# A change to a kernel

A Trainium2 kernel in Tile. Each change is traced through the code before it is run; then its result is given, and at the end why.

## The inputs

From the reference program:

~~~python
D_MODEL = 1024
BATCH = 1
SEQ = 512
DEPTH = 2
SB_HEADS = 4
SB_HEAD_DIM = 128
SB_WIDTH = SB_HEADS * SB_HEAD_DIM
SB_BLOCK = 128
SSM_D_INNER = 3 * D_MODEL // 2
SSM_HEAD_DIM = 64
SSM_HEADS = SSM_D_INNER // SSM_HEAD_DIM
SSM_GROUPS = 8
SSM_STATE = 128
SSM_CONV = 4
SSM_CHUNK = 128
SSM_CONV_DIM = SSM_D_INNER + 2 * SSM_GROUPS * SSM_STATE
FFN_HIDDEN = 2816
NORM_EPS = 1e-6
DT_MIN = 1e-3
DT_MAX = 1e-1
IN_WIDTH = 3 * SB_WIDTH + SSM_D_INNER + SSM_CONV_DIM + SSM_HEADS + 2 * D_MODEL
IN_SPLITS = (
    SB_WIDTH,
    2 * SB_WIDTH,
    3 * SB_WIDTH,
    3 * SB_WIDTH + SSM_D_INNER,
    3 * SB_WIDTH + SSM_D_INNER + SSM_CONV_DIM,
    3 * SB_WIDTH + SSM_D_INNER + SSM_CONV_DIM + SSM_HEADS,
    3 * SB_WIDTH + SSM_D_INNER + SSM_CONV_DIM + SSM_HEADS + D_MODEL,
)
kernel_name = "hybrid_stickbreaking_mamba2_macaron"
_drawn_inputs = setup_inputs
def setup_inputs(seed: int = 0) -> dict:
    key = jax.random.key(seed)
    ks = jax.random.split(key, 24)
    def dense(k, shape, fan_in):
        return jax.random.normal(k, shape, jnp.float32) * (fan_in ** -0.5)
    def gain(k, width):
        return 1.0 + 0.02 * jax.random.normal(k, (DEPTH, width), jnp.float32)
    dt = jnp.exp(jax.random.uniform(ks[8], (DEPTH, SSM_HEADS), jnp.float32,
                                    minval=math.log(DT_MIN), maxval=math.log(DT_MAX)))
    dt_bias = dt + jnp.log(-jnp.expm1(-dt))
    a_log = jnp.log(jax.random.uniform(ks[9], (DEPTH, SSM_HEADS), jnp.float32, minval=1.0, maxval=16.0))
    return {
        "x": jax.random.normal(ks[0], (BATCH, SEQ, D_MODEL), jnp.float32),
        "ffn1_norm": gain(ks[1], D_MODEL),
        "ffn1_w_up": dense(ks[2], (DEPTH, D_MODEL, 2 * FFN_HIDDEN), D_MODEL),
        "ffn1_w_down": dense(ks[3], (DEPTH, FFN_HIDDEN, D_MODEL), FFN_HIDDEN),
        "mix_norm": gain(ks[4], D_MODEL),
        "w_in": dense(ks[5], (DEPTH, D_MODEL, IN_WIDTH), D_MODEL),
        "conv_w": dense(ks[6], (DEPTH, SSM_CONV, SSM_CONV_DIM), SSM_CONV),
        "conv_b": 0.02 * jax.random.normal(ks[7], (DEPTH, SSM_CONV_DIM), jnp.float32),
        "dt_bias": dt_bias,
        "a_log": a_log,
        "d_skip": 1.0 + 0.02 * jax.random.normal(ks[10], (DEPTH, SSM_HEADS), jnp.float32),
        "ssm_norm": gain(ks[11], SSM_D_INNER),
        "w_branch_sb": dense(ks[12], (DEPTH, SB_WIDTH, D_MODEL), SB_WIDTH),
        "w_branch_ssm": dense(ks[13], (DEPTH, SSM_D_INNER, D_MODEL), SSM_D_INNER),
        "w_out": dense(ks[14], (DEPTH, D_MODEL, D_MODEL), D_MODEL),
        "ffn2_norm": gain(ks[15], D_MODEL),
        "ffn2_w_up": dense(ks[16], (DEPTH, D_MODEL, 2 * FFN_HIDDEN), D_MODEL),
        "ffn2_w_down": dense(ks[17], (DEPTH, FFN_HIDDEN, D_MODEL), FFN_HIDDEN),
        "final_norm": 1.0 + 0.02 * jax.random.normal(ks[18], (D_MODEL,), jnp.float32),
    }
def setup_inputs(seed=0):
    import zlib
    import numpy as np
    out = dict(_drawn_inputs(seed))
    spreads = {}
    factors = {'ffn1_norm': 4.034,
     'conv_b': 2.958,
     'd_skip': 7.104,
     'ssm_norm': 4.299,
     'ffn2_norm': 5.583,
     'final_norm': 2.906}
    for name, (base, spread) in spreads.items():
        noise = np.random.default_rng([zlib.crc32(name.encode()), seed]).standard_normal(out[name].shape)
        drawn = base * np.exp(spread * noise) if base else spread * noise
        out[name] = __import__('jax').numpy.asarray(drawn.astype(out[name].dtype))
    for name, factor in factors.items():
        out[name] = (out[name] * factor).astype(out[name].dtype)
    return out
~~~

## The kernel

This version passes the check below. Parts that the changes do not touch are left out, as marked.

~~~python
from contextlib import ExitStack
from functools import partial
import concourse.bass as bass
import concourse.tile as tile
from concourse import mybir
from concourse.masks import make_identity
F32 = mybir.dt.float32
F32R = mybir.dt.float32r
I32 = mybir.dt.int32
AF = mybir.ActivationFunctionType
ALU = mybir.AluOpType
PSUM = bass.MemoryType.PSUM
DRAM = bass.MemoryType.DRAM
ENGINES = {mybir.EngineType.SP, mybir.EngineType.PE, mybir.EngineType.Activation, mybir.EngineType.DVE, mybir.EngineType.Pool}
P = 128
SEQ = 512
NT = SEQ // P
DM = 1024
KB = DM // P
DEPTH = 2
SBH = 4
SBW = SBH * P
DIN = 1536
GROUPS = 8
HPG = 3
HD = 64
GW = HPG * HD
HEADS = GROUPS * HPG
FFN = 2816
FB = FFN // P
SEVEN = ("11", "12", "s2", "s1", "s3", "s4", "22")
# ... lines 32 to 34 left out
OFF_Q, OFF_K, OFF_V = 0, SBW, 2 * SBW
OFF_Z = 3 * SBW
OFF_X = OFF_Z + DIN
OFF_B = OFF_X + DIN
OFF_C = OFF_B + GROUPS * P
OFF_DT = OFF_C + GROUPS * P
OFF_GS = OFF_DT + HEADS
OFF_GM = OFF_GS + DM
G_FFN1, G_MIX, G_FFN2, G_FIN = 0, 8, 16, 24
G_SSM = 32
G_DTB = 44
G_ALOG = G_DTB + HEADS
G_D = G_ALOG + HEADS
# ... lines 48 to 54 stand in the diff
NCONV = (DIN // P + 2 * GROUPS) * TAPS
def group_steps():
    gates = iter([(t, m) for m in range(FRONT) for t in ("gs", "gm")])
    for p in range(GROUPS // 2):
# ... lines 59 to 68 left out
def conv_at(kind, i):
    if kind == "x":
        return OFF_X + i * P, i * TAPS
    at = (OFF_B, OFF_C)[kind == "c"] + i * P
    return at, (DIN // P + GROUPS * (kind == "c") + i) * TAPS
def ssm_rows():
    rows = []
    for p in range(GROUPS // 2):
        a, b = 2 * p * GW, (2 * p + 1) * GW
# ... lines 78 to 89 stand in the diff
    return {(0, 1): 6}.get((layer, f), 0)
def leading(layer, f):
    return [(layer, f, "pair", j, part) for j, parts in
            ((0, SEVEN[:2]), (2, SEVEN[:2]), (0, SEVEN[2:]), (2, SEVEN[2:])) for part in parts]
def unit_order(layer):
    def ffn(f):
        for s, (j0, j1) in enumerate(slices(layer, f)):
            start = j0
            if s == 0 and not pairs_from(layer, f):
                for key in leading(layer, f):
                    yield key, KB
                j0 = 4
            for j in range(j0, j1):
# ... lines 103 to 105 left out
                elif j % 2 == 0:
                    for part in SEVEN:
                        yield (layer, f, "pair", j, part), KB
# ... lines 109 to 117 stand in the diff
            for u in range(NT):
                yield (layer, "z", i, u), 2 * 2 * GW // P + (i == 0)
        else:
            yield (layer, kind, i), KB
    for m in MERGE_ORDER[:2]:
        yield (layer, "bsb", m), SBH
    for m in MERGE_ORDER[:AHEAD]:
        yield (layer, "bssm", m, 0), 6
    for i, m in enumerate(MERGE_ORDER):
# ... lines 127 to 134 stand in the diff
def all_units():
    table, off = {}, 0
    for layer in range(DEPTH):
        for key, n in unit_order(layer):
            table[key] = (off, n)
            if "pair" not in key or key[-1] in STORED:
                off += n * P * P
    return table, off
class Builder:
    LOOK = 2
    AHEAD = 4
    PITCH = 5
    ROOM = 3
    def __init__(self, ctx, tc, xT, wflat, par, taps, out):
        self.tc, self.nc = tc, tc.nc
        self.ctx = ctx
        self.xT, self.wflat, self.par, self.taps, self.out = xT, wflat, par, taps, out
        self.units, _ = all_units()
# ... lines 153 to 156 left out
        self.side = []
        self.xd = None
        self.now, self.burst, self.free, self.held = 0, -1, {}, 0
        self.sums, self.early, self.summed = {}, {}, 0
        for i, key in enumerate(self.keys):
            if key[2:] == ("gate", 0):
                first = i + 4
            if key[2:] == ("pair", 0, "11"):
                first = i - 4
# ... lines 166 to 173 left out
    def t(self, pool, shape, tag, dtype=F32, bufs=None):
        return pool.tile(list(shape), dtype, tag=tag, name=self.name(tag), bufs=bufs)
    def tables(self, logs):
        if logs and not self.logs:
            self.nc.scalar.preload_act_table_set("natural_log_exp_and_others")
        self.logs = logs
    def spawn(self, gen, wait=0, first=False):
        self.side.insert(0 if first else len(self.side), [gen, wait])
    def tick(self):
        self.now += 1
        for task in list(self.side):
            task[1] -= 1
            if task[1] <= 0:
                try:
                    task[1] = next(task[0])
                except StopIteration:
                    self.side.remove(task)
# ... lines 191 to 207 left out
        return self.t(self.mp, [P, SEQ], tag, bufs=self.ROOM)
# ... lines 209 to 215 left out
        key = self.keys[i]
# ... lines 217 to 223 left out
        for key in self.early.get(i, ()):
# ... lines 225 to 228 left out
        for part in {"s1": ("22",), "s3": ("11",), "s2": ("22", "11"), "s4": ("12",)}[key[-1]]:
# ... lines 230 to 233 left out
    def add(self, key):
        base = key[:-1]
# ... lines 236 to 243 left out
    def parts_of(self, key):
        if "pair" in key:
            at = 48 if key[-1] in ("11", "12", "s4") else 16
# ... lines 247 to 251 left out
        key = self.keys[i]
# ... lines 253 to 292 left out
        mm(ps, a[0], b[0], start=start, stop=False, **kw)
        mm(ps, a[1], b[0], start=False, stop=False, **kw)
        mm(ps, a[0], b[1], start=False, stop=stop, **kw)
    def dense(self, ps, w, rhs, k0, k1, start=True, stop=True, each=None, base=None):
# ... lines 297 to 303 left out
        ps = self.t(self.pmm, [P, SEQ], "mm")
        self.dense(ps, self.unit(*key), rhs, 0, self.units[key][1])
        return ps
    def project(self, *key, swap=False, aside=False):
        ps = self.t(self.pa, [P, SEQ], "pa") if aside else self.t(self.pmm, [P, SEQ], "mm")
        w, normed = self.unit(*key), self.normed
        if swap and not normed and self.scaled_blocks >= KB // 2:
            new = []
            each = self.swapped(new)
            for _ in range(len(self.hx)):
                next(each)
            self.dense(ps, w, self.h, 0, KB, each=each)
            self.h, self.normed = new, True
        else:
            self.dense(ps, w, self.h, 0, KB)
        return ps, normed
# ... lines 320 to 336 left out
        nc, half, m = self.nc, SEQ // 2, k + KB // 2
# ... lines 338 to 350 left out
        two = []
# ... lines 352 to 360 left out
    def open_norm(self, tiles, gain):
        self.tt, self.normed, self.scaled_blocks = tiles, False, 0
        self.spawn(self.scale_blocks(gain))
    def split(self, parts, src, scale=None):
        hi, lo = parts
        if scale is None:
            self.nc.scalar.copy(hi, src)
        else:
            self.nc.scalar.activation(hi, src, AF.Copy, scale=scale)
        yield 1
        if scale is None:
            self.nc.vector.tensor_tensor(lo, src, hi.bitcast(F32), op=ALU.subtract)
        else:
            self.nc.vector.scalar_tensor_tensor(lo, src, scale, hi.bitcast(F32), op0=ALU.mult, op1=ALU.subtract)
    def pair(self, pool, tags, shape=(P, SEQ)):
        return tuple(self.t(pool, shape, tag, F32R) for tag in tags)
# ... lines 377 to 393 left out
        for _ in raws:
            w.append(self.parts_of(self.keys[0]))
        ps = [self.t(self.pa, [P, SEQ], "pa") for _ in raws]
# ... lines 397 to 416 left out
    def consts(self):
# ... lines 418 to 429 left out
        with self.tc.tile_pool(name="cst_tmp", bufs=1, reuse_waits="tile") as tp:
# ... lines 431 to 446 left out
        nc.scalar.activation(hi, x, AF.Copy, scale=gain[:, m:m + 1])
# ... lines 448 to 463 left out
        two = [self.t(self.nrm, [P, SEQ], tag, F32R) for tag in ("rs", "sq")]
        nc.scalar.copy(two[0], self.acc)
        yield 2
        nc.vector.tensor_tensor(two[1], self.acc, two[0].bitcast(F32), op=ALU.subtract)
        yield gap
        ps = self.t(self.ptr, [P, SEQ], "pt")
        for part in two:
# ... lines 471 to 474 left out
        nc.scalar.activation(y, ps, AF.Ln, scale=-1.0 / DM, bias=self.eps)
        nc.scalar.activation(y, y, AF.Exp, scale=-0.5)
        nc.scalar.activation(v, ps, AF.Identity, scale=-1.0 / DM, bias=self.eps)
# ... lines 478 to 482 left out
    def scaled(self, r, ps, scale=None):
        nc = self.nc
        while self.rs is None:
            yield 1
        if scale is None:
            nc.vector.tensor_tensor(r, ps, self.rs, op=ALU.mult)
        else:
            nc.vector.scalar_tensor_tensor(r, ps, scale, self.rs, op0=ALU.mult, op1=ALU.mult)
# ... lines 491 to 498 left out
        self.gated[g.name] = True
# ... lines 500 to 506 left out
    def seven(self, base, fp, first, fourth, second, third):
        nc, half, n = self.nc, SEQ // 2, KB // 2
# ... lines 509 to 528 left out
        while None in self.diff:
# ... lines 530 to 546 left out
    def pair_of_blocks(self, base, fp, two):
        nc, half = self.nc, SEQ // 2
# ... lines 549 to 551 left out
        def activate(g, c, cols):
# ... lines 553 to 568 left out
            yield from self.split([t.rearrange("p (j t) -> p j t", j=2)[:, :, cols] for t in two], r)
        def normed_up(c):
            while self.rs is None:
                yield 1
            self.normed_half(nc.gpsimd, c, c, b)
            yield 3
# ... lines 575 to 596 stand in the diff
        self.nc.vector.scalar_tensor_tensor(x, pd, 0.5, x, op0=ALU.mult, op1=ALU.add)
        if last:
            yield from self.x_final(m, gain, 2 if self.tp is None else 3)
    def x_final(self, m, gain, gap=2):
        x = self.x[m]
        yield 1
        if gain is not None:
            yield from self.norm_split(m, gain)
            if self.tp is not None and m >= KB // 2:
# ... lines 606 to 617 left out
    def ending(self, base, act, n, fp):
        nc, half = self.nc, SEQ // 2
        blocks, units, squares, self.closing = OUT_ORDER[-3:], {}, {}, 0
        gain = self.pars[0][:, G_FIN:G_FIN + KB]
# ... lines 622 to 635 left out
        def finish(cols):
            ps = self.t(self.ptr, [P, SEQ], "pt")[:, :half]
            nc.tensor.matmul(ps, self.ones, self.acc[:, cols], start=True, stop=False)
            nc.tensor.matmul(ps, self.ones, squares[cols.start], start=False, stop=True)
            y = self.t(fp, [P, SEQ], "c", bufs=2)[:, :half]
            t, v = (self.t(fp, [P, SEQ], "a")[:, :half] for _ in range(2))
            nc.scalar.activation(y, ps, AF.Ln, scale=1.0 / DM, bias=self.eps)
            nc.scalar.activation(y, y, AF.Exp, scale=-0.5)
            nc.vector.tensor_scalar(v, ps, 1.0 / DM, EPS, op0=ALU.mult, op1=ALU.add)
            if not cols.start:
                yield 2
            nc.vector.tensor_tensor(t, y, v, op=ALU.mult)
            nc.vector.scalar_tensor_tensor(t, t, -0.5, y, op0=ALU.mult, op1=ALU.mult)
            nc.vector.scalar_tensor_tensor(y, t, 1.5, y, op0=ALU.add, op1=ALU.mult)
            for m in range(KB):
                if m in (2, 3) and not cols.start:
                    while self.closing < m - 1:
                        yield 1
                if m % 2 == 0 and (cols.start or m == 0):
                    yield 1
                r = self.xg[m][:, cols]
                if m in blocks:
                    nc.vector.scalar_tensor_tensor(r, self.x[m][:, cols], gain[:, m:m + 1], y,
                                                   op0=ALU.mult, op1=ALU.mult)
                else:
                    nc.vector.tensor_tensor(r, r, y, op=ALU.mult)
                (nc.scalar if m % 2 and cols.start else nc.sync).dma_start(self.out[m][:, cols], r)
        for m in blocks:
            self.xg[m] = self.t(self.hp, [P, SEQ], "hhi", F32R).bitcast(F32)
        for h in range(2):
            cols = slice(h * half, (h + 1) * half)
# ... lines 667 to 680 left out
        while half not in squares:
            self.tick()
        for _ in range(2):
# ... lines 684 to 686 left out
    def ffn(self, layer, f, gain, gain_next):
        tc = self.tc
        with tc.tile_pool(name=f"act{layer}{f}", bufs=8, reuse_waits="tile") as ap, \
                tc.tile_pool(name=f"ffn{layer}{f}", bufs=3, reuse_waits="tile") as fp:
# ... lines 691 to 749 left out
    def dt_stage(self, layer):
        nc, mp = self.nc, self.mp
        par = self.pars[layer]
# ... lines 753 to 761 left out
        nc.scalar.activation(u, u, AF.Exp, scale=-1.0)
# ... lines 763 to 792 left out
        self.cum_d = self.t(self.dr, [HEADS, SEQ], "cum_d")
# ... lines 794 to 796 left out
    def transposed(self, src, n=NT, aside=False):
        pt = self.t(self.pa, [P, SEQ], "pa") if aside else self.t(self.ptr, [P, SEQ], "pt")
        for c in range(n):
# ... lines 800 to 817 stand in the diff
        assert self.normed
        pitch = self.units[key + (0,)][1] * P // 2
        ps = []
        for u in range(NT):
            w = self.unit(*key, u)
            for c in range(NT):
                if u == 0:
                    ps.append(self.t(self.pmm, [P, SEQ], "mm")[:, :n])
                for k in range(2):
                    ks, cs = slice(k * pitch, k * pitch + n), slice(c * P, (c + 1) * P)
                    self.mm3(ps[c], [t[:, cs] for t in self.h[2 * u + k]], [t[:, ks] for t in w],
                             u + k == 0, u == NT - 1 and k == 1)
                    if n == SEQ or c % 2 == 0 or k == 0:
                        self.tick()
                if u == NT - 1:
                    self.spawn(done(c, ps[c]))
    def v_part(self, c, ps):
        two = self.pair(self.yt, ("yt", "yt"))
        yield from self.split(two, ps)
        self.v[c] = two
    def causal(self, ap, op):
        self.nc.gpsimd.affine_select(out=ap, in_=ap, pattern=[[1, P]], compare_op=op, fill=0.0,
                                     base=0, channel_multiplier=-1)
    def attention(self, h, parts):
        nc, mp = self.nc, self.mp
# ... lines 843 to 855 left out
        pzs, sps, ws, bufs, behind = {}, {}, {}, {}, {}
# ... lines 857 to 893 left out
        def weights(j):
# ... lines 895 to 902 left out
            for part in behind.get(j, ()):
                nc.tensor.matmul(pz[:, P:n], self.nones, part, start=False, stop=False, skip_group_check=True)
            for part in sps[j]:
                nc.tensor.matmul(pz[:, :n], self.ntri, part, start=False, stop=part is sps[j][1],
                                 skip_group_check=True)
            yield 1 if n < 300 else 2
            w = self.scratch[:, bufs[j], :n]
            nc.scalar.activation(w, pz[:, :n], AF.Exp)
# ... lines 911 to 916 stand in the diff
            ws[j] = two
        self.spawn(scores(3), first=True)
        yield 1
        self.spawn(scores(2), first=True)
        self.spawn(weights(3), first=True)
        self.spawn(weights(2), first=True)
        while 3 not in ws:
            yield 1
        self.spawn(scores(1), first=True)
        self.spawn(weights(1), first=True)
        while 2 not in ws:
            yield 1
        self.spawn(scores(0), first=True)
        self.spawn(weights(0), first=True)
        while 0 not in sps:
# ... lines 932 to 934 left out
        while len(ws) < NT or len(self.v) < NT:
            yield 1
        yield 3 if h < SBH - 1 else 2
        po = self.t(self.ptr, [P, SEQ], "pt")
# ... lines 939 to 946 stand in the diff
        while len(self.y_sb) < SBH or not self.dt_done:
            yield 1
        self.tables(False)
    def conv_block(self, kind, i, ps):
        nc, mp = self.nc, self.mp
        r = yield from self.take("raw")
        u = yield from self.take("cv")
        _, k0 = conv_at(kind, i)
# ... lines 955 to 958 left out
        nc.scalar.activation(u, ps, AF.Identity, scale=tap[KCONV - 1], bias=tap[KCONV])
# ... lines 960 to 965 left out
        yield from self.opened()
        nc.scalar.activation(r, u, AF.Tanh)
        yield 1
# ... lines 969 to 974 stand in the diff
        self.give("raw")
        if kind != "x":
            self.give("cv")
        yield 3
        if kind == "x":
            p, i = divmod(i, 3)
            yield from self.meet("pt", (10, 4 + 3 * (p == 0), 10)[i])
# ... lines 982 to 1032 left out
        self.cumb = self.t(self.mp, [P, HPG, SEQ], "cumb", bufs=1)
# ... lines 1034 to 1037 left out
    def ssd_group(self, layer, g):
        nc, mp, tok = self.nc, self.mp, None
        par = self.pars[layer]
        h0 = g * HPG
        proj = self.ssm[g]
        while self.ssd_on or not {"c", "btok", ("x", g % 2), ("x", 1 + g % 2)} <= set(proj):
            yield 1
        tok = self.tok
# ... lines 1046 to 1055 stand in the diff
            return ap.unsqueeze(2).to_broadcast([P, HPG, HD])
        def col(band, c):
            return tok[:, band, h0:h0 + HPG, c]
        def span(c):
            return slice(c * P, (c + 1) * P)
        def weighted(c):
            xws[c] = self.t(mp, [P, HPG, HD], "xw")
            nc.gpsimd.tensor_tensor(xws[c], heads(xs[:, c, :]), wide(col(3, c)), op=ALU.mult)
        def prepare(c):
            dec = decs[c] = self.t(mp, [P, HPG, P], "dec")
            x = heads(xs[:, c, :])
            if c < 2:
                weighted(c)
            xdts[c] = self.t(mp, [P, HPG, HD], "xdt")
            nc.gpsimd.tensor_tensor(xdts[c], x, wide(col(0, c)), op=ALU.mult)
            for i in range(HPG):
                nc.scalar.activation(dec[:, i, :], cumb[:, i, span(c)], AF.Relu, scale=-1.0,
                                     bias=tok[:, 1, h0 + i, c:c + 1])
            nc.scalar.activation(dec, dec, AF.Exp, scale=-1.0)
# ... lines 1075 to 1081 stand in the diff
            if c == NT - 1:
                return
            pu = pc[:, P:P + GW]
            nc.tensor.matmul(pu, btok[:, c, :], xws[c].rearrange("p h d -> p (h d)"), start=True, stop=True)
            new = states[c] = self.t(mp, [P, GW], "state")
            yield 1
            if c:
                nc.vector.tensor_tensor(heads(new), heads(states[c - 1]), wide(col(4, c)), op=ALU.mult)
# ... lines 1090 to 1094 left out
        def outer(c0):
            two = (c0, c0 + 1)
            near, far = (self.t(self.pa, [P, SEQ], "pa") for _ in range(2))
            for c in two:
                for i in range(HPG):
                    at = (c - c0) * GW + i * HD
                    nc.tensor.matmul(near[:, at:at + HD], decs[c][:, i, :], xdts[c][:, i, :], start=True, stop=True)
            for c in two:
                if c:
# ... lines 1104 to 1109 stand in the diff
            for c in two:
                if c:
                    nc.vector.tensor_tensor(heads(t1[:, c - c0, :]), heads(far[:, (c - c0) * GW:(c - c0 + 1) * GW]),
                                            wide(col(2, c)), op=ALU.mult)
            yield 1
            some = slice(1 if c0 == 0 else 0, 2)
            nc.gpsimd.tensor_tensor(yc[:, some], yc[:, some], t1[:, some], op=ALU.add)
            for c in two:
                while ("z", c) not in proj:
# ... lines 1119 to 1124 left out
            sq = self.t(mp, [P, 2, GW], "t1", bufs=1)
            for c in two:
                nc.scalar.activation(sq[:, c - c0, :], y[:, c, :], AF.Square, accum_out=ss[:, c:c + 1])
                finished.append(c)
        def later(*steps):
            for wait, step in steps:
                yield wait
# ... lines 1132 to 1138 stand in the diff
            self.spawn(inner(c, self.t(self.ptr, [P, SEQ], "pt"), 0))
        self.spawn(later((2, partial(decay, 0)), (2, partial(decay, 1)), (1, partial(weighted, 2))))
        yield 8
        self.held = 1
        self.gather(1, 1, 0)
        pc = self.t(self.ptr, [P, SEQ], "pt")
        self.spawn(inner(2, pc, 0))
        self.spawn(inner(3, pc, P + GW))
# ... lines 1147 to 1152 stand in the diff
        decay(3)
        self.held = 0
        if g < GROUPS - 1:
            self.spawn(self.next_cum(g + 1), 1)
# ... lines 1157 to 1169 stand in the diff
        tail = self.tail
        yn = yield from self.take("raw")
        yn = yn.rearrange("p (c d) -> p c d", d=P)
        side = slice(HD * (g % 2), HD * (g % 2) + HD)
# ... lines 1174 to 1180 stand in the diff
        yield 5
        if g == GROUPS - 1:
            self.gather(1, 2, 2)
        for src, blk in todo:
            yield from self.meet("pa", 8 if g < GROUPS - 1 else 0)
            pt = self.transposed(src.rearrange("p c d -> p (c d)"), aside=True).rearrange("p c d -> p (c d)")
            self.spawn(self.y_part(pt, blk, par[:, G_SSM + blk:G_SSM + blk + 1]))
        self.give("raw")
        self.groups_left -= 1
# ... lines 1190 to 1192 left out
        self.nc.scalar.activation(hi, pt, AF.Copy, scale=gain)
        yield 1
        self.nc.vector.scalar_tensor_tensor(lo, pt, gain, hi.bitcast(F32), op0=ALU.mult, op1=ALU.subtract)
        self.y_ssm[blk] = (hi, lo)
    def sigma(self, ps, r, spill=None):
        yield 1
        if len(self.y_sb) < SBH or not self.dt_done:
            self.nc.scalar.copy(r, ps)
            ps = r
        yield from self.opened()
        self.nc.scalar.activation(r, ps, AF.Tanh, scale=0.5)
        if spill is None:
            self.gated[r.name] = True
# ... lines 1206 to 1211 stand in the diff
        self.nc.vector.scalar_tensor_tensor(r, r, 1.0, ps, op0=ALU.add, op1=ALU.mult)
    def merge(self, ps, gs, gm, mg):
        yield from self.gated_part(ps, gm)
        self.nc.vector.tensor_tensor(gs, gs, gm, op=ALU.add)
        yield 1
        two = self.pair(mg, ("mhi", "mlo"))
        yield from self.split(two, gs)
        self.merged.append(two)
    def mix_out(self, ps, m, gain):
        x = self.x[m]
        self.nc.vector.scalar_tensor_tensor(x, ps, 0.5, x, op0=ALU.mult, op1=ALU.add)
        yield from self.x_final(m, gain)
    def mixer(self, layer):
        nc, tc = self.nc, self.tc
# ... lines 1226 to 1259 stand in the diff
                r = self.t(gp, [P, SEQ], t)
                self.spawn(self.sigma(ps, r, self.gd[2 * m + (t == "gm")] if m < EARLY else None))
                return r
            def branch_sb(m):
# ... lines 1264 to 1283 stand in the diff
                for g in range(GROUPS):
                    self.spawn(self.ssd_group(layer, g))
                for kind, i in group_steps():
                    if kind == "z":
                        self.by_tokens(partial(self.z_part, layer, i), 2 * GW + HEADS * (i == 0), layer, "z", i)
                    elif kind in ("gs", "gm"):
                        gates.setdefault(i, []).append(open_gate(kind, i))
                    else:
                        self.spawn(self.conv_block(kind, i, self.project(layer, kind, i)[0]))
# ... lines 1293 to 1298 left out
                for m in MERGE_ORDER[:AHEAD]:
                    first_half(m)
                self.flush()
            with tc.tile_pool(name=f"mg{layer}", bufs=KB, reuse_waits="tile") as mg, \
                    tc.tile_pool(name=f"gr{layer}", bufs=2, reuse_waits="tile") as gr:
                self.merged = []
                def refill(i):
                    m = MERGE_ORDER[i]
# ... lines 1307 to 1313 stand in the diff
                        refill(i + 4)
                refill(2)
                refill(3)
                for i, m in enumerate(MERGE_ORDER):
                    if i >= AHEAD:
# ... lines 1319 to 1328 stand in the diff
                    nc.sync.dma_start(self.x[m], xd[m])
                    ps = self.t(self.pmm, [P, SEQ], "mm")
                    self.dense(ps, self.unit(layer, "out", m), self.merged, 0, KB)
                    if m == 0:
                        self.norm_start()
# ... lines 1334 to 1341 stand in the diff
        self.spool = self.tc.tile_pool(name=self.name("spool"), bufs=2, side="right", reuse_waits="tile")
        self.sx = self.spool.__enter__()
    def close_t(self):
        self.spool.__exit__(None, None, None)
        self.tpool.__exit__(None, None, None)
        self.tp = None
    def build(self):
        nc, tc, enter = self.nc, self.tc, self.ctx.enter_context
# ... lines 1350 to 1352 left out
        self.wraw = enter(tc.tile_pool(name="wraw", bufs=3))
        self.wsp = enter(tc.tile_pool(name="wsp", bufs=3))
        self.dr = enter(tc.tile_pool(name="dr", bufs=2, space=DRAM))
# ... lines 1356 to 1366 left out
        for _ in range(10):
# ... lines 1368 to 1372 left out
        for layer in range(DEPTH):
            par = self.pars[layer]
# ... lines 1375 to 1386 left out
def lay_out(inputs):
# ... lines 1388 to 1392 left out
    for layer in range(DEPTH):
        w_in = a["w_in"][layer]
        w_ssm = a["w_branch_ssm"][layer][rows]
        dt_w = np.zeros((DM, 64), np.float32)
        dt_w[:, :HEADS] = w_in[:, OFF_DT:OFF_DT + HEADS]
        for key, n in unit_order(layer):
            kind = key[1] if key[1] not in (0, 1, 2) else key[2]
            if kind == "pair":
                if key[-1] not in STORED:
                    continue
                r0, half = {"11": (0, 0), "12": (DM // 2, 0), "s1": (0, 1), "22": (DM // 2, 1)}[key[-1]]
# ... lines 1404 to 1410 stand in the diff
                w = a[f"ffn{key[1]}_w_up"][layer]
                c0 = key[3] * P + (FFN if kind == "up" else 0)
                blk = w[:, c0:c0 + P]
            elif kind == "down":
                j0, j1 = slices(layer, key[1])[key[3]]
                blk = a[f"ffn{key[1]}_w_down"][layer][j0 * P:j1 * P, key[4] * P:(key[4] + 1) * P]
            elif kind in ("q", "k"):
                c0 = {"q": OFF_Q, "k": OFF_K}[kind] + key[2] * P
                blk = w_in[:, c0:c0 + P]
            elif kind in ("v", "z"):
                c0, width = (OFF_V, SBW) if kind == "v" else (OFF_Z + key[2] * 2 * GW, 2 * GW)
# ... lines 1422 to 1427 left out
            elif kind in ("x", "b", "c"):
                c0, _ = conv_at(kind, key[2])
                blk = w_in[:, c0:c0 + P]
            elif kind in ("gs", "gm"):
                c0 = (OFF_GS if kind == "gs" else OFF_GM) + key[2] * P
# ... lines 1433 to 1441 left out
            off, _ = table[key]
            dst = flat[off:off + n * P * P].reshape(P, n, P)
            dst[...] = blk.reshape(n, P, P).transpose(1, 0, 2)
    par = np.zeros((DEPTH, P, NPAR), np.float32)
    taps = np.zeros((DEPTH, P, NCONV), np.float32)
    for layer in range(DEPTH):
# ... lines 1448 to 1454 left out
        for kind, n in (("x", DIN // P), ("b", GROUPS), ("c", GROUPS)):
            for i in range(n):
                c0, k0 = conv_at(kind, i)
# ... lines 1458 to 1464 left out
def kernel(**inputs):
# ... lines 1466 to 1472 left out
    for name, a in lay_out(inputs).items():
        a = _np.ascontiguousarray(a)
        arrays[f"in_{name}_dram"] = a
        args.append(nc.dram_tensor(f"in_{name}_dram", a.shape, _mybir.dt.from_np(a.dtype), kind="ExternalInput").ap())
# ... lines 1477 to 1482 left out
~~~

## The check

Each version is built for the chip and then run in the instruction-level simulator with its race detector on. The run must end, and the outputs must be finite and agree with the reference within bounds. A version can fail by a data race, a semaphore race, a deadlock, NaN or inf, wrong values, a read of memory that it has not written, or a refusal by the build. The simulator fills memory that was never written with NaN and refuses most reads of bytes that still belong to an earlier tile. Tile gives a tile its slot at its first write; tiles of one tag take their slots in the order in which the code first writes them, while other ready work may be reordered; a deadlock over slots is found when the kernel is built.

## Change 1, to the kernel above

~~~diff
--- before.py
+++ after.py
@@ -48,7 +48,8 @@
 NPAR = G_D + HEADS
 EARLY = 6
 FRONT = 2
-AHEAD = 2
+ROUGH = (4, 5)
+AHEAD = 4
 MERGE_ORDER = tuple(range(EARLY, KB)) + tuple(range(EARLY))
 OUT_ORDER = tuple(i // 2 + KB // 2 * (i % 2) for i in range(KB))
 TAPS = KCONV + 1
@@ -78,12 +79,11 @@
         rows += list(range(a, a + P)) + list(range(b, b + P))
         rows += list(range(a + P, a + GW)) + list(range(b + P, b + GW))
     return rows
-def qkv_order():
-    for h in range(SBH):
-        yield from (("q", h), ("k", h))
-        if h == SBH - 2:
-            for u in range(NT):
-                yield "v", u
+def opening_order():
+    for m in ROUGH:
+        yield from (("gs", m), ("gm", m))
+    for u in range(NT):
+        yield "v", u
 def slices(layer, f):
     return ((0, 8), (8, 16), (16, 22)) if (layer, f) == (DEPTH - 1, 2) else ((0, 6), (6, 14), (14, 22))
 def pairs_from(layer, f):
@@ -109,9 +109,9 @@
             for m in OUT_ORDER:
                 yield (layer, f, "down", s, m), j1 - start
     yield from ffn(1)
-    for key in leading(layer, 0):
+    for key in leading(layer, 0) + [(layer, 0, "pair", 4, part) for part in SEVEN]:
         yield key, KB
-    for t, h in qkv_order():
+    for t, h in opening_order():
         yield (layer, t, h), KB
     for kind, i in group_steps():
         if kind == "z":
@@ -127,8 +127,8 @@
         if i >= AHEAD:
             yield (layer, "bssm", m, 0), 6
         yield (layer, "bssm", m, 1), 6
-        if i + 2 < KB:
-            yield (layer, "bsb", MERGE_ORDER[i + 2]), SBH
+        if 0 < i < KB - 1:
+            yield (layer, "bsb", MERGE_ORDER[i + 1]), SBH
     for m in OUT_ORDER:
         yield (layer, "out", m), KB
     yield from ffn(2)
@@ -575,22 +575,26 @@
             up2.append(c)
         return self.seven(base, fp, lambda g: self.spawn(activate(g, up1, a)), lambda c: self.spawn(normed_up(c)),
                           lambda g: self.spawn(activate(g, up2, b)), up1.append)
-    def four_gates(self, base, m, fp):
-        nc, half = self.nc, SEQ // 2
+    def four_blocks(self, base, fp):
+        nc, half, j0 = self.nc, SEQ // 2, base[-1]
         a, b = slice(0, half), slice(half, SEQ)
-        def squash(src, t, cols, scale):
+        def finish(src, t, cols, scale):
             while self.rs is None:
                 yield 1
             r = self.t(fp, [P, SEQ], "c", bufs=2) if t and cols is a else src
             self.normed_half(nc.vector, r, src, cols)
             yield 2
-            self.tables(False)
-            nc.scalar.activation(r, r, AF.Tanh, scale=scale)
-            yield 4
+            if j0 < SBH:
+                to, at = self.qd, 2 * j0
+            else:
+                to, at = self.gd, 2 * FRONT
+                self.tables(False)
+                nc.scalar.activation(r, r, AF.Tanh, scale=scale)
+                yield 4
             for j in range(2):
-                nc.sync.dma_start(self.gd[2 * (m + j) + t][:, cols], r[:, j * half:(j + 1) * half])
+                nc.sync.dma_start(to[at + 2 * j + t][:, cols], r[:, j * half:(j + 1) * half])
         def take(*how):
-            return lambda src: self.spawn(squash(src, *how))
+            return lambda src: self.spawn(finish(src, *how))
         return self.seven(base, fp, take(0, a, 0.5), take(1, b, -0.5), take(0, b, 0.5), take(1, a, -0.5))
     def down(self, pd, m, gain, last):
         x = self.x[m]
@@ -800,18 +804,12 @@
             cs = slice(c * P, (c + 1) * P)
             self.nc.tensor.transpose(pt[:, cs], src[:, cs], self.ident)
         return pt[:, :n * P].rearrange("p (c d) -> p c d", d=P)
-    def qkv_parts(self, t, ps, normed, parts):
-        scale = P ** -0.5 if t == "q" else None
-        if normed:
-            two = self.pair(self.yt, ("yt", "yt"))
-            yield from self.split(two, ps, scale)
-            parts[t] = two
-            return
+    def reloaded(self, t, h, parts):
         r = yield from self.take("raw")
-        yield from self.scaled(r, ps, scale)
-        yield 2
+        self.nc.sync.dma_start(r, self.qd[2 * h + (t == "k")])
+        yield 7
         two = self.pair(self.yt, ("yt", "yt"))
-        yield from self.split(two, r)
+        yield from self.split(two, r, P ** -0.5 if t == "q" else -1.0)
         self.give("raw")
         parts[t] = two
     def by_tokens(self, done, n, *key):
@@ -911,6 +909,8 @@
             yield 1
             self.causal(w[:, :P], ALU.is_gt)
             yield 1
+            while self.heads_out < h:
+                yield 1
             two = self.pair(mp, [("bT", "cT", "btok", "dec")[j]] * 2, (P, n))
             yield from self.split(two, w)
             self.scratch_free.append(bufs[j])
@@ -939,8 +939,9 @@
         for j in range(NT):
             self.mm3(po[:, j * P:], [t[:, h * P:(h + 1) * P] for t in self.v[j]], ws[j], j == 0, j == NT - 1,
                      skip_group_check=True)
+        self.heads_out = h + 1
         yield 2
-        two = self.pair(self.yo, ("ohi", "olo"))
+        two = self.pair(self.xp, ("x", "x"))
         yield from self.split(two, po)
         self.y_sb.append(two)
     def opened(self):
@@ -969,6 +970,8 @@
         if self.cumb is None:
             self.load_cum(0)
         dst = u
+        while kind != "x" and self.passed < i - 2:
+            yield 1
         if kind != "x":
             dst = self.ssm[i][kind] = self.t(mp, [P, SEQ], kind + "T")
         nc.vector.scalar_tensor_tensor(dst, r, 1.0, u, op0=ALU.add, op1=ALU.mult)
@@ -1046,10 +1049,9 @@
         self.ssd_on = True
         xs, bt, ct, btok = (proj[k] for k in ("x", "b", "c", "btok"))
         cumb = self.cumb
-        y = self.t(mp, [P, NT, GW], "y", bufs=1)
         ss = self.t(mp, [P, NT], "ss")
         decs, xdts, xws, states, sums = {}, {}, {}, {}, {}
-        finished = []
+        finished, begun = [], []
         def heads(ap):
             return ap.rearrange("p (h d) -> p h d", d=HD)
         def wide(ap):
@@ -1075,7 +1077,16 @@
             yield 1
             nc.gpsimd.affine_select(out=dec, in_=dec, pattern=[[0, HPG], [1, P]], compare_op=ALU.is_ge, fill=0.0,
                                     base=0, channel_multiplier=-1)
-            nc.gpsimd.tensor_tensor(heads(y[:, c, :]), x, wide(par[:, G_D + h0:G_D + h0 + HPG]), op=ALU.mult)
+        def direct(c0):
+            while self.y_busy not in (None, g):
+                yield 1
+            if self.y_busy is None:
+                self.y_busy = g
+                begun.append(self.t(mp, [P, NT, GW], "y", bufs=1))
+            for c in (c0, c0 + 1):
+                nc.gpsimd.tensor_tensor(heads(begun[0][:, c, :]), heads(xs[:, c, :]),
+                                        wide(par[:, G_D + h0:G_D + h0 + HPG]), op=ALU.mult)
+            begun.append(c0)
         def inner(c, pc, at):
             cb = sums[c] = pc[:, at:at + P]
             nc.tensor.matmul(cb, bt[:, span(c)], ct[:, span(c)], start=True, stop=True)
@@ -1104,6 +1115,9 @@
                     nc.tensor.matmul(far[:, (c - c0) * GW:(c - c0 + 1) * GW], ct[:, span(c)], states[c - 1],
                                      start=True, stop=True)
             yield 2
+            while c0 not in begun:
+                yield 1
+            y = begun[0]
             yc = y[:, c0:c0 + 2, :]
             nc.vector.tensor_tensor(yc, near[:, :2 * GW].rearrange("p (c d) -> p c d", c=2), yc, op=ALU.add)
             t1 = self.t(mp, [P, 2, GW], "t1", bufs=1)
@@ -1132,7 +1146,8 @@
                 step()
         self.spawn(prepare(0))
         self.spawn(prepare(1), 3)
-        yield 5
+        self.spawn(direct(0), 7)
+        yield 7 if g else 5
         self.gather(1, 0, 2)
         self.held = 2
         for c in range(2):
@@ -1147,6 +1162,7 @@
         self.spawn(outer(0))
         self.spawn(prepare(2), 3)
         self.spawn(prepare(3), 5)
+        self.spawn(direct(2), 6)
         yield 8
         decay(2)
         yield 2
@@ -1157,13 +1173,17 @@
         yield 2
         self.gather(1, 2, 0)
         self.spawn(outer(2))
+        yield 2
+        self.passed = g
         while len(finished) < NT:
             yield 1
         self.give("xs")
         yield 1
+        y = begun[0]
         rstd = self.t(mp, [P, NT], "gny")
         nc.gpsimd.tensor_scalar(ss, ss, 1.0 / GW, EPS, op0=ALU.mult, op1=ALU.add)
         nc.gpsimd.tensor_tensor(rstd, ss, self.root, op=ALU.pow)
+        self.ssd_on = False
         yield 3
         if g % 2 == 0:
             self.tail = self.t(self.nrm, [P, NT, P], "acc")
@@ -1174,7 +1194,7 @@
         nc.vector.tensor_tensor(yn, y[:, :, :P], rstd.unsqueeze(2).to_broadcast([P, NT, P]), op=ALU.mult)
         for c in range(NT):
             nc.scalar.activation(tail[:, c, side], y[:, c, P:], AF.Copy, scale=rstd[:, c:c + 1])
-        self.ssd_on = False
+        self.y_busy = None
         todo = [(yn, 3 * (g // 2) + g % 2)]
         if g % 2:
             todo.append((tail, 3 * (g // 2) + 2))
@@ -1206,6 +1226,16 @@
         else:
             yield 5
             self.nc.sync.dma_start(spill, r)
+    def rough(self, ps, r, spill):
+        yield 1
+        yield from self.scaled(r, ps)
+        yield 3
+        self.nc.sync.dma_start(spill, r)
+    def finer(self, *tiles):
+        yield 6
+        for r in tiles:
+            self.nc.scalar.activation(r, r, AF.Tanh, scale=0.5)
+            self.gated[r.name] = True
     def gated_part(self, ps, r):
         while r.name not in self.gated:
             yield 1
@@ -1226,34 +1256,31 @@
         self.y_sb, self.y_ssm = [], [None] * (DIN // P)
         gain = self.pars[layer][:, G_MIX:G_MIX + KB]
         self.gd = self.t(self.dr, [2 * EARLY, P, SEQ], "gd")
-        front = ExitStack()
-        fp = front.enter_context(tc.tile_pool(name=f"front{layer}", bufs=2, reuse_waits="tile"))
-        four = [self.four_gates((layer, 0, "pair", j), FRONT + j, fp) for j in range(0, EARLY - FRONT, 2)]
-        for part in four:
-            next(part)
-        for part in four:
-            for _ in part:
-                pass
-        self.close_t()
-        self.open_norm(self.x, gain)
-        self.hx = []
-        first = []
-        order = list(qkv_order())
-        for i in range(4):
-            while i == 3 and self.scaled_blocks < KB // 2:
-                self.tick()
-            first.append(self.project(layer, *order[i], swap=i == 3, aside=i < 2))
-        xd, self.xd = self.xd, None
-        front.close()
-        self.xpool.__exit__(None, None, None)
+        self.qd = self.t(self.dr, [2 * SBH, P, SEQ], "qd")
         with ExitStack() as mix:
             enter = mix.enter_context
+            gp = enter(tc.tile_pool(name=f"gates{layer}", bufs=2, reuse_waits="tile"))
+            def rough_gate(i):
+                t, m = order[i]
+                ps, _ = self.project(layer, t, m, swap=i == 3, aside=i < 2)
+                r = self.t(gp, [P, SEQ], t)
+                self.spawn(self.rough(ps, r, self.gd[2 * m + (t == "gm")]))
+            order = list(opening_order())
+            with tc.tile_pool(name=f"front{layer}", bufs=2, reuse_waits="tile") as fp:
+                four = [self.four_blocks((layer, 0, "pair", j), fp) for j in (0, 2, 4)]
+                for part in four[:2]:
+                    next(part)
+                for part in four:
+                    for _ in part:
+                        pass
+                self.close_t()
+                self.open_norm(self.x, gain)
+                self.hx = []
+                rough_gate(0)
+            xd, self.xd = self.xd, None
             branches = ExitStack()
-            self.yo = branches.enter_context(
-                tc.tile_pool(name=f"yo{layer}", bufs=SBH, side="right", reuse_waits="tile"))
             self.yt = branches.enter_context(
                 tc.tile_pool(name=f"yt{layer}", bufs=24, side="right", reuse_waits="tile"))
-            gp = enter(tc.tile_pool(name=f"gates{layer}", bufs=2, reuse_waits="tile"))
             gates, self.gated = {}, {}
             def open_gate(t, m):
                 ps, _ = self.project(layer, t, m)
@@ -1264,20 +1291,22 @@
                 self.spawn(self.gated_part(self.product(self.y_sb, layer, "bsb", m), gates[m][0]))
             with tc.tile_pool(name=f"mp{layer}", bufs=2, reuse_waits="tile") as self.mp:
                 self.attention_on, self.ssd_on, self.dt_done = False, False, False
-                self.groups_left, self.cumb = GROUPS, None
+                self.groups_left, self.cumb, self.y_busy, self.passed = GROUPS, None, None, -1
                 self.room = {"raw": self.ROOM, "cv": self.ROOM, "xs": 3, "z": NT}
                 self.v, self.ssm = {}, [{} for _ in range(GROUPS)]
                 self.scratch, self.scratch_free = self.t(self.mp, [P, HPG, SEQ], "cumb", bufs=1), list(range(HPG))
                 parts = [{} for _ in range(SBH)]
-                for i, (t, h) in enumerate(order):
-                    if t == "v":
-                        if h == 0:
-                            self.by_tokens(self.v_part, SEQ, layer, "v")
-                        continue
-                    ps, normed = first[i] if i < len(first) else self.project(layer, t, h)
-                    self.spawn(self.qkv_parts(t, ps, normed, parts[h]))
-                    if t == "k":
-                        self.spawn(self.attention(h, parts[h]), 8 + h if h < 2 else 0)
+                self.heads_out = 0
+                for h in range(SBH):
+                    for t in ("q", "k"):
+                        self.spawn(self.reloaded(t, h, parts[h]))
+                for h in range(SBH):
+                    self.spawn(self.attention(h, parts[h]))
+                for i in range(1, 4):
+                    while i == 3 and self.scaled_blocks < KB // 2:
+                        self.tick()
+                    rough_gate(i)
+                self.by_tokens(self.v_part, SEQ, layer, "v")
                 self.conv = self.t(self.mp, [P, NCONV], "conv", bufs=1)
                 nc.sync.dma_start(self.conv, self.taps[layer])
                 nc.vector.tensor_scalar(self.conv, self.conv, 0.5, None, op0=ALU.mult)
@@ -1307,7 +1336,10 @@
                     gates[m] = [self.t((gp, gr)[i // 2 % 2], [P, SEQ], t) for t in ("gs", "gm")]
                     for r, src in zip(gates[m], self.gd[2 * m:2 * m + 2]):
                         nc.sync.dma_start(r, src)
-                        self.gated[r.name] = True
+                        if m not in ROUGH:
+                            self.gated[r.name] = True
+                    if m in ROUGH:
+                        self.spawn(self.finer(*gates[m]))
                 def merge(i, ps):
                     yield from self.merge(ps, *gates.pop(MERGE_ORDER[i]), mg)
                     if i + 4 < KB:
@@ -1319,10 +1351,11 @@
                         first_half(m)
                     self.dense(sums[m], self.unit(layer, "bssm", m, 1), self.y_ssm, 6, 12, start=False)
                     self.spawn(merge(i, sums.pop(m)))
-                    if i + 2 < KB:
-                        branch_sb(MERGE_ORDER[i + 2])
+                    if 0 < i < KB - 1:
+                        branch_sb(MERGE_ORDER[i + 1])
                 gain = self.pars[layer][:, G_FFN2:G_FFN2 + KB]
                 branches.close()
+                self.xpool.__exit__(None, None, None)
                 self.open_x()
                 self.open_t()
                 for m in OUT_ORDER:
@@ -1334,8 +1367,8 @@
                     self.spawn(self.mix_out(ps, m, gain))
     def open_x(self):
         self.xpool = self.tc.tile_pool(name=self.name("xpool"), bufs=KB, side="right", reuse_waits="tile")
-        xp = self.xpool.__enter__()
-        self.x = [self.t(xp, [P, SEQ], "x") for _ in range(KB)]
+        self.xp = self.xpool.__enter__()
+        self.x = [self.t(self.xp, [P, SEQ], "x") for _ in range(KB)]
     def open_t(self):
         self.tpool = self.tc.tile_pool(name=self.name("tpool"), bufs=2, side="right", reuse_waits="tile")
         self.tp = self.tpool.__enter__()
@@ -1404,7 +1437,7 @@
                 if key[1]:
                     w, c0 = a[f"ffn{key[1]}_w_up"][layer], half * FFN
                 else:
-                    w, c0 = w_in, (OFF_GS, OFF_GM)[half] + FRONT * P
+                    w, c0 = w_in, ((OFF_Q, OFF_K)[half] if key[3] < SBH else (OFF_GS, OFF_GM)[half] + (FRONT - SBH) * P)
                 w, c0 = w[r0:r0 + DM // 2], c0 + key[3] * P
                 blk = np.concatenate([w[:, c0:c0 + P], w[:, c0 + P:c0 + 2 * P]])
             elif kind in ("gate", "up"):
~~~

### Trace

1. Hunks in order.
 - `AHEAD` 2→4, `ROUGH = (4, 5)`: PSUM tag "mm" and the unit table.
 - `opening_order` replaces `qkv_order`. Pair 4 joins the mixer's leading pairs, and "bsb" units move to `0 < i < KB - 1`.
 - `four_blocks`: q/k go to DRAM `qd`, gates to `gd`.
 - `reloaded`: tag "raw", pool `yt`. `heads_out` orders tags bT/cT/btok/dec; head outputs move to pool `xp`, tag "x".
 - `passed` delays b/c conv outputs. `direct`, `begun` and `y_busy` guard tile "y"; `ssd_on` clears earlier.
 - `rough` and `finer`: gates spilled before tanh.
 - Mixer: pool order, `qd`, later exit of `xpool`. Merge: refill and `branch_sb` moved. `lay_out`: weight columns.

2. Do the units match their consumption? The table gives pair 0 "11","12", pair 2 "11","12", the rest of 0, the rest of 2, then all of pair 4. The code calls `next` on `four[:2]`, then drains 0, 2, 4. This matches if `seven` yields first after two parts, which the passing code's two pairs already need. Then come gs4, gm4, gs5, gm5, v0..v3: `rough_gate(0)`, `rough_gate(1..3)`, `by_tokens`. For "bsb", the first two stand before the merge loop; i=1 emits `MERGE_ORDER[2]` and i=6 emits `MERGE_ORDER[7]`, eight in total. Table and loop carry the same condition at the same place.

3. Do weights and destinations agree? Pair 0 has columns OFF_Q+0 and OFF_K+0 for heads 0 and 1; `to[at + 2*j + t]` with at=0 fills qd 0..3. Pair 2 has at=4 and fills 4..7. The reader takes `qd[2*h + (t == "k")]`, so h=3 reads 6 and 7. Pair 4: `(FRONT - SBH) * P + 4 * P` = 2P, gates 2 and 3, and at=4 fills gd 4..7. Rough gates 4 and 5 fill gd 8..11, and `sigma` spills 0 and 1 into 0..3. All 12 entries have one writer.

4. Signs. The t=1 sources carried scale -0.5 against 0.5, so they hold the negated product. For q/k no tanh runs and the stored k is negated; `reloaded` splits with -1.0 for k and P**-0.5 for q. In `split`, hi is the rounded scaled value and lo is src·scale−hi. The values are right.

5. Is `qd` written in trace order before it is read? `finish` for pair 2 waits for `rs`, then 2, then stores. Pair 4's seven products and `rough_gate(0)` come before any `reloaded` task is spawned. The DRAM tile is tracked, so the DMA read waits for the store. The tile r has its activation traced 7 ticks later, with Tile's wait on the DMA.

6. Front pool closing: the last `finish` of pair 4 needs its first tick, then 2, then 4, so about 7 ticks before its DMA is traced. `rough_gate(0)` runs a dense product over KB=8 blocks. The tick lines in `dense` are left out; one tick a block would cover it. The margin is thin, yet nothing printed shows a miss.

7. `xd, self.xd = self.xd, None` now follows one projection, not four. The spill of x lies in lines left out, so no fault can be claimed. `by_tokens` asserts `self.normed`; the swap at i == 3, preceded by the loop until `scaled_blocks` reaches 4, still sets it. The product returned there used the old state, and `rough` always scales by `rs`, which fits all four.

8. Pool `xp`: 8 slots, and y_sb needs 4 heads × 2 = 8 tiles of [P, SEQ] at four bytes. The old x tiles are read by the norm blocks, which are traced before v exists, and every po needs `len(self.v) == NT`. The new first writes therefore depend only on earlier readers. `yo` took the same 16 KiB a partition. Right-side nesting: `yt` opens above `xpool` and closes through `branches.close()` before `xpool` exits. The last "bsb" matmul is traced at i=6, before that exit.

9. `yt`: 16 tiles for q/k, 8 for v, 24 slots in all; y_ssm reuses them once read.

10. Can `heads_out` lock? Head 1's weights stop before allocating bT until head 0's po matmuls are traced. The exp is already traced by then, so that pz is not held. The scratch slice is held, but head 0 passed its own last scores before head 1 starts (`while 0 not in sps`). Head 0 needs only v, produced by the main thread. No cycle.

11. The y tile. `direct(0)` sets `y_busy = g` and allocates; `begun` becomes [tile, 0]. `direct(2)` sees y_busy == g and appends 2. `outer(0)` and `outer(2)` wait for their number and take `begun[0]`. Group g+1, started early by `ssd_on = False`, stops at y_busy until g's last reads (yn and four copies) are traced, after which `y_busy = None`. If both direct tasks wait, the first spawned runs first. All four chunk slices are written before they are read.

12. Early `ssd_on`: dec, xdt and state of group g were read before `finished` was full. rstd and ss have two slots, and g+1's rstd needs y, so it comes after g's uses. `tail` is captured locally before the next even group overwrites the attribute.

13. `passed`: b/c of group 2 wait for passed ≥ 0, those of group 7 for ≥ 5; groups 0 and 1 do not wait, since -1 ≥ i-2. Could the waiting convs hold all three "raw" places while yn of an older group wants one? At i=4,5 four b/c blocks exist. A pair of groups takes about 7 projections of 8 ticks plus 32 for z, near 90, against roughly 35 ticks a group, so `passed` should keep up. The step order is left out; this stays a possible weakness, not a demonstrated hang.

14. PSUM with `AHEAD = 4`: `by_tokens` already keeps four "mm" tiles live, so four sums fit. Two branch products precede them and are read by `gated_part` without needing later PE work. i=0 opens no branch; at i=1 the branch product takes the slot freed by merge 0, and at i=4 `first_half` takes one freed by an earlier merge. No merge needs a PE product queued behind its own blocker.

15. Gates: `branch_sb(order[i+1])` needs refill(i+1), done in merge i-3. For i=5 that is refill(6), from merge 2. `finer` tanhs both tiles without a yield between, and the branch task is spawned before merge 6, so gs is multiplied before `gs + gm`. Merge 7 has the same order.

16. The weighing: the riskiest new access is the early start of group g+1 against tile "y", closed by `while self.y_busy not in (None, g)`. The thinnest points are the front pool's exit and the "raw" places behind `passed`, neither shown to fail. The forecast is a pass.

Verdict before the run: it passes the check (chance of passing: 75 in 100).

### Result

The version passed the check. It also gave the right result on a Trainium2 chip.

## Why change 1 passed

A near version deadlocked:

~~~text
DeadlockException: Deadlock detected!
Tile wraw_950_5970 (needed by I-5971, InstDMACopy from kernel.py::220) is waiting for a slot of tag 'wraw' of pool 'wraw' (bufs=3); all of that tag's slots are held by wraw_910_5764, wraw_921_5818, wraw_939_5907.
Tile cT_937_5904 (needed by I-5905, InstTensorScalarPtr from kernel.py::975) is waiting for a slot of tag 'cT' of pool 'mp0' (bufs=2); all of that tag's slots are held by cT_864_5559, cT_906_5753.
If the tiles on a line above must be live at the same time, raise bufs= for their tag or give some of them another tag.
  line 1492, in kernel: with _tile.TileContext(nc) as tc:
~~~

From that version to this one (the hunks that bear on the fault; 6 others are left out):

~~~diff
--- before.py
+++ after.py
@@ -971,4 +971,6 @@
             self.load_cum(0)
         dst = u
+        while kind != "x" and self.passed < i - 2:
+            yield 1
         if kind != "x":
             dst = self.ssm[i][kind] = self.t(mp, [P, SEQ], kind + "T")
@@ -1077,5 +1078,14 @@
             nc.gpsimd.affine_select(out=dec, in_=dec, pattern=[[0, HPG], [1, P]], compare_op=ALU.is_ge, fill=0.0,
                                     base=0, channel_multiplier=-1)
-            nc.gpsimd.tensor_tensor(heads(y[:, c, :]), x, wide(par[:, G_D + h0:G_D + h0 + HPG]), op=ALU.mult)
+        def direct(c0):
+            while self.y_busy not in (None, g):
+                yield 1
+            if self.y_busy is None:
+                self.y_busy = g
+                begun.append(self.t(mp, [P, NT, GW], "y", bufs=1))
+            for c in (c0, c0 + 1):
+                nc.gpsimd.tensor_tensor(heads(begun[0][:, c, :]), heads(xs[:, c, :]),
+                                        wide(par[:, G_D + h0:G_D + h0 + HPG]), op=ALU.mult)
+            begun.append(c0)
         def inner(c, pc, at):
             cb = sums[c] = pc[:, at:at + P]
@@ -1106,4 +1116,7 @@
                                      start=True, stop=True)
             yield 2
+            while c0 not in begun:
+                yield 1
+            y = begun[0]
             yc = y[:, c0:c0 + 2, :]
             nc.vector.tensor_tensor(yc, near[:, :2 * GW].rearrange("p (c d) -> p c d", c=2), yc, op=ALU.add)
@@ -1159,11 +1174,15 @@
         self.gather(1, 2, 0)
         self.spawn(outer(2))
+        yield 2
+        self.passed = g
         while len(finished) < NT:
             yield 1
         self.give("xs")
         yield 1
+        y = begun[0]
         rstd = self.t(mp, [P, NT], "gny")
         nc.gpsimd.tensor_scalar(ss, ss, 1.0 / GW, EPS, op0=ALU.mult, op1=ALU.add)
         nc.gpsimd.tensor_tensor(rstd, ss, self.root, op=ALU.pow)
+        self.ssd_on = False
         yield 3
         if g % 2 == 0:
@@ -1176,5 +1195,5 @@
         for c in range(NT):
             nc.scalar.activation(tail[:, c, side], y[:, c, P:], AF.Copy, scale=rstd[:, c:c + 1])
-        self.ssd_on = False
+        self.y_busy = None
         todo = [(yn, 3 * (g // 2) + g % 2)]
         if g % 2:
@@ -1273,5 +1292,5 @@
             with tc.tile_pool(name=f"mp{layer}", bufs=2, reuse_waits="tile") as self.mp:
                 self.attention_on, self.ssd_on, self.dt_done = False, False, False
-                self.groups_left, self.cumb = GROUPS, None
+                self.groups_left, self.cumb, self.y_busy, self.passed = GROUPS, None, None, -1
                 self.room = {"raw": self.ROOM, "cv": self.ROOM, "xs": 3, "z": NT}
                 self.v, self.ssm = {}, [{} for _ in range(GROUPS)]
~~~

The easiest place to break is the "cT" tag of pool `mp0`, with two slots. A third `conv_block` result, first written by `nc.vector.scalar_tensor_tensor(dst, r, 1.0, u, ...)`, needs the slot of the group two earlier. That slot frees only after that group's `inner` and `outer` matmuls read `ct`. By the Tile rule, slots go out in the order the code writes the tiles. If the new write is placed before those matmuls in the code, it can wait on work behind it.

The near version lacks `while kind != "x" and self.passed < i - 2`. Its message shows this wait: cT_937 for I-5905, an InstTensorScalarPtr, with both slots held by cT_864 and cT_906, while the weight load I-5971 waits for one of three 'wraw' slots. Likely the held-up vector write stops the work that would release weights, and the group's remaining matmuls need those weights' products or places behind them; the message does not name that link.

Here `self.passed = g` comes two ticks after `self.spawn(outer(2))`, so the last `ct` reads are written first. Group 2 waits for group 0, group 7 for group 5. `ssd_on = False` also comes earlier, made safe for tile "y" by `while self.y_busy not in (None, g)`.

The trace in hindsight. The forecast was right, but the decisive danger was only half seen. Step 13 read `passed` correctly (group 2 waits for ≥ 0, group 7 for ≥ 5), yet treated it only as a possible hold on "raw", never as what orders the two-slot "cT" reuse. Steps 11 and 12 do close the early start of the next group.

Step 13 is false in "plus 32 for z, near 90": z has n of 384 or 408, not SEQ, so `by_tokens` ticks 6 times per u, 24 in all, and its own 7 × 8 gives 80. The 8 ticks a projection rest on left-out lines, as do step 6's margin, step 7's `xd` and step 9's reuse by `y_ssm`. The pass settles the open doubts of steps 6, 7 and 13 for this build.

To carry over. When a change lets producers run ahead in a tag with two slots, check that the third tile's first write is placed in the code after the last read of the first, and find the line that holds it there.
